# A trailing block of unread matmuls of several shapes and dtypes after the last FFN's output stores

A Trainium2 kernel in Tile, reviewed for correctness before it was run.

## The reference

~~~python
import jax, jax.numpy as jnp
from jax import lax
import numpy as np
D_MODEL = 1024
BATCH = 1
SEQ = 256
DEPTH = 2
N_MIXERS = 2
N_A = (DEPTH + 1) // 2
N_B = DEPTH // 2
EPS = 1e-6
A_HEADS = 4
A_DQK = D_MODEL // 8
A_DV = D_MODEL // 4
A_CHUNK = 64
A_TOK = 2 * A_HEADS * A_DQK + 2 * A_HEADS * A_DV + 2 * A_HEADS
B_HEADS = 16
B_KV_HEADS = 2
B_GROUP = B_HEADS // B_KV_HEADS
B_HD = D_MODEL // 16
B_WINDOW = 128
B_BLOCK = 128
B_TOK = (B_HEADS + 2 * B_KV_HEADS) * B_HD
ROT_DIM = B_HD // 4
ROPE_THETA = 500000.0
N_MEM = 256
M_HEADS = 4
M_HD = D_MODEL // 8
M_Q = M_HEADS * M_HD
A_IN = A_TOK + M_Q
B_IN = B_TOK + M_Q
A_OUT = A_HEADS * A_DV + M_Q
B_OUT = B_HEADS * B_HD + M_Q
D_FF = 256 * ((8 * D_MODEL // 3 + 255) // 256)
kernel_name = 'hybrid_mlstm_swa_sink_memxattn_macaron'
def rms_norm(x, g):
    xf = x.astype(jnp.float32)
    y = xf * lax.rsqrt(jnp.mean(xf * xf, axis=-1, keepdims=True) + EPS)
    return (y * g.astype(jnp.float32)).astype(x.dtype)
def swiglu(x, w_in, w_out):
    gate, up = jnp.split(x @ w_in, 2, axis=-1)
    return (jax.nn.silu(gate) * up) @ w_out
def rope_tables(positions):
    inv_freq = ROPE_THETA ** (-jnp.arange(0, ROT_DIM, 2, dtype=jnp.float32) / ROT_DIM)
    ang = positions.astype(jnp.float32)[..., None] * inv_freq
    return jnp.cos(ang), jnp.sin(ang)
def apply_partial_rope(x, cos, sin):
    half = ROT_DIM // 2
    x1, x2, rest = x[..., :half], x[..., half:ROT_DIM], x[..., ROT_DIM:]
    c, s = cos[:, :, None, :], sin[:, :, None, :]
    return jnp.concatenate([x1 * c - x2 * s, x2 * c + x1 * s, rest], axis=-1)
def mlstm_chunkwise(q, k, v, i_pre, logf):
    bsz, nh, t, dk = q.shape
    dv = v.shape[-1]
    nc = t // A_CHUNK
    def chunks(a):
        a = a.reshape(a.shape[:2] + (nc, A_CHUNK) + a.shape[3:])
        return jnp.moveaxis(a, 2, 0)
    causal = jnp.tril(jnp.ones((A_CHUNK, A_CHUNK), dtype=bool))
    def step(carry, inp):
        c_st, n_st, m_st = carry
        qc, kc, vc, ic, fc = inp
        b = jnp.cumsum(fc, axis=-1)
        log_d = b[..., :, None] - b[..., None, :] + ic[..., None, :]
        log_d = jnp.where(causal, log_d, -jnp.inf)
        m_inter = b + m_st[..., None]
        m_t = jnp.maximum(m_inter, jnp.max(log_d, axis=-1))
        s = jnp.einsum('bhjd,bhsd->bhjs', qc, kc) * jnp.exp(log_d - m_t[..., None])
        inter = jnp.exp(m_inter - m_t)
        num = (jnp.einsum('bhjs,bhsv->bhjv', s, vc)
               + inter[..., None] * jnp.einsum('bhjd,bhvd->bhjv', qc, c_st))
        den = jnp.sum(s, axis=-1) + inter * jnp.einsum('bhjd,bhd->bhj', qc, n_st)
        h = num / jnp.maximum(jnp.abs(den), jnp.exp(-m_t))[..., None]
        b_last = b[..., -1]
        log_w = b_last[..., None] - b + ic
        m_new = jnp.maximum(b_last + m_st, jnp.max(log_w, axis=-1))
        w = jnp.exp(log_w - m_new[..., None])
        decay = jnp.exp(b_last + m_st - m_new)
        c_new = decay[..., None, None] * c_st + jnp.einsum('bhsv,bhsd->bhvd', w[..., None] * vc, kc)
        n_new = decay[..., None] * n_st + jnp.einsum('bhs,bhsd->bhd', w, kc)
        return (c_new, n_new, m_new), h
    init = (jnp.zeros((bsz, nh, dv, dk), jnp.float32),
            jnp.zeros((bsz, nh, dk), jnp.float32),
            jnp.zeros((bsz, nh), jnp.float32))
    xs = (chunks(q * dk ** -0.5), chunks(k), chunks(v), chunks(i_pre), chunks(logf))
    _, hs = lax.scan(step, init, xs)
    return jnp.moveaxis(hs, 0, 2).reshape(bsz, nh, t, dv)
def mlstm_heads(tok, gate_b, h_norm_g):
    bsz, t, _ = tok.shape
    o1 = A_HEADS * A_DQK
    o2 = 2 * o1
    o3 = o2 + A_HEADS * A_DV
    o4 = o3 + A_HEADS * A_DV
    f32 = jnp.float32
    q = tok[..., :o1].reshape(bsz, t, A_HEADS, A_DQK).transpose(0, 2, 1, 3).astype(f32)
    k = tok[..., o1:o2].reshape(bsz, t, A_HEADS, A_DQK).transpose(0, 2, 1, 3).astype(f32)
    v = tok[..., o2:o3].reshape(bsz, t, A_HEADS, A_DV).transpose(0, 2, 1, 3).astype(f32)
    o_gate = jax.nn.sigmoid(tok[..., o3:o4].astype(f32))
    gates = tok[..., o4:].astype(f32) + gate_b.astype(f32)
    i_pre = gates[..., :A_HEADS].transpose(0, 2, 1)
    logf = jax.nn.log_sigmoid(gates[..., A_HEADS:]).transpose(0, 2, 1)
    h = mlstm_chunkwise(q, k, v, i_pre, logf).transpose(0, 2, 1, 3)
    h = rms_norm(h, h_norm_g.reshape(A_HEADS, A_DV)).reshape(bsz, t, A_HEADS * A_DV)
    return (h * o_gate).astype(tok.dtype)
def swa_heads(tok, cos, sin, q_norm_g, k_norm_g, sinks):
    bsz, t, _ = tok.shape
    f32 = jnp.float32
    nq = B_HEADS * B_HD
    nk = B_KV_HEADS * B_HD
    q = tok[..., :nq].reshape(bsz, t, B_HEADS, B_HD).astype(f32)
    k = tok[..., nq:nq + nk].reshape(bsz, t, B_KV_HEADS, B_HD).astype(f32)
    v = tok[..., nq + nk:].reshape(bsz, t, B_KV_HEADS, B_HD).astype(f32)
    q = apply_partial_rope(rms_norm(q, q_norm_g), cos, sin) * B_HD ** -0.5
    k = apply_partial_rope(rms_norm(k, k_norm_g), cos, sin)
    nb = t // B_BLOCK
    qb = q.reshape(bsz, nb, B_BLOCK, B_KV_HEADS, B_GROUP, B_HD)
    kb = k.reshape(bsz, nb, B_BLOCK, B_KV_HEADS, B_HD)
    vb = v.reshape(bsz, nb, B_BLOCK, B_KV_HEADS, B_HD)
    def band(a):
        prev = jnp.concatenate([jnp.zeros_like(a[:, :1]), a[:, :-1]], axis=1)
        return jnp.moveaxis(jnp.concatenate([prev, a], axis=2), 1, 0)
    qi = jnp.arange(B_BLOCK)[:, None]
    kj = jnp.arange(2 * B_BLOCK)[None, :]
    diff = B_BLOCK + qi - kj
    in_window = (diff >= 0) & (diff < B_WINDOW)
    sink = sinks.astype(f32).reshape(B_KV_HEADS, B_GROUP)[None, :, :, None, None]
    def block(args):
        n, qn, kn, vn = args
        valid = in_window & ((n * B_BLOCK - B_BLOCK + kj) >= 0)
        s = jnp.einsum('bqhgd,bkhd->bhgqk', qn, kn)
        s = jnp.where(valid, s, -jnp.inf)
        m = jnp.maximum(jnp.max(s, axis=-1, keepdims=True), sink)
        p = jnp.exp(s - m)
        denom = jnp.sum(p, axis=-1, keepdims=True) + jnp.exp(sink - m)
        return jnp.einsum('bhgqk,bkhd->bqhgd', p / denom, vn)
    out = lax.map(block, (jnp.arange(nb), jnp.moveaxis(qb, 1, 0), band(kb), band(vb)))
    return jnp.moveaxis(out, 0, 1).reshape(bsz, t, nq).astype(tok.dtype)
def memory_heads(xq, mem_k, mem_v, q_norm_g, k_norm_g):
    bsz, t, _ = xq.shape
    f32 = jnp.float32
    q = rms_norm(xq.reshape(bsz, t, M_HEADS, M_HD).astype(f32), q_norm_g)
    k = rms_norm(mem_k.astype(f32), k_norm_g)
    s = jnp.einsum('bthd,bmhd->bhtm', q, k) * M_HD ** -0.5
    p = jax.nn.softmax(s, axis=-1)
    o = jnp.einsum('bhtm,bmhd->bthd', p, mem_v.astype(f32))
    return o.reshape(bsz, t, M_Q).astype(xq.dtype)
def setup_inputs(seed: int = 0) -> dict:
    key = jax.random.key(seed)
    ks = jax.random.split(key, 32)
    f32 = jnp.float32
    def normal(k, shape, scale):
        return jax.random.normal(k, shape, f32) * scale
    def gain(k, shape):
        return 1.0 + 0.05 * jax.random.normal(k, shape, f32)
    x = normal(ks[0], (BATCH, SEQ, D_MODEL), 1.0)
    mem = normal(ks[1], (BATCH, N_MEM, D_MODEL), 1.0)
    start = jax.random.randint(ks[2], (BATCH, 1), 0, 4096, dtype=jnp.int32)
    positions = start + jnp.arange(SEQ, dtype=jnp.int32)[None, :]
    i_bias = normal(ks[3], (N_A, A_HEADS), 0.1)
    f_bias = jnp.linspace(3.0, 6.0, A_HEADS, dtype=f32)[None, :] + normal(ks[4], (N_A, A_HEADS), 0.1)
    return {
        'x': x,
        'mem': mem,
        'positions': positions,
        'mem_norm_g': gain(ks[5], (D_MODEL,)),
        'mem_w_kv': normal(ks[6], (D_MODEL, 2 * M_Q), D_MODEL ** -0.5),
        'ffn1_norm_g': gain(ks[7], (DEPTH, D_MODEL)),
        'ffn1_w_in': normal(ks[8], (DEPTH, D_MODEL, 2 * D_FF), D_MODEL ** -0.5),
        'ffn1_w_out': normal(ks[9], (DEPTH, D_FF, D_MODEL), 0.5 * D_FF ** -0.5),
        'mix_norm_g': gain(ks[10], (DEPTH, D_MODEL)),
        'ffn2_norm_g': gain(ks[11], (DEPTH, D_MODEL)),
        'ffn2_w_in': normal(ks[12], (DEPTH, D_MODEL, 2 * D_FF), D_MODEL ** -0.5),
        'ffn2_w_out': normal(ks[13], (DEPTH, D_FF, D_MODEL), 0.5 * D_FF ** -0.5),
        'xa_q_norm_g': gain(ks[14], (DEPTH, M_HD)),
        'xa_k_norm_g': gain(ks[15], (DEPTH, M_HD)),
        'a_w_in': normal(ks[16], (N_A, D_MODEL, A_IN), D_MODEL ** -0.5),
        'a_gate_b': jnp.concatenate([i_bias, f_bias], axis=-1),
        'a_h_norm_g': gain(ks[17], (N_A, A_HEADS * A_DV)),
        'a_w_out': normal(ks[18], (N_A, A_OUT, D_MODEL), 0.5 * A_OUT ** -0.5),
        'b_w_in': normal(ks[19], (N_B, D_MODEL, B_IN), D_MODEL ** -0.5),
        'b_q_norm_g': gain(ks[20], (N_B, B_HD)),
        'b_k_norm_g': gain(ks[21], (N_B, B_HD)),
        'b_sinks': normal(ks[22], (N_B, B_HEADS), 0.5),
        'b_w_out': normal(ks[23], (N_B, B_OUT, D_MODEL), 0.5 * B_OUT ** -0.5),
    }
def reference(x, mem, positions, mem_norm_g, mem_w_kv, ffn1_norm_g, ffn1_w_in, ffn1_w_out,
              mix_norm_g, ffn2_norm_g, ffn2_w_in, ffn2_w_out, xa_q_norm_g, xa_k_norm_g,
              a_w_in, a_gate_b, a_h_norm_g, a_w_out,
              b_w_in, b_q_norm_g, b_k_norm_g, b_sinks, b_w_out):
    bsz, n_mem, _ = mem.shape
    mem_kv = rms_norm(mem, mem_norm_g) @ mem_w_kv
    mem_k = mem_kv[..., :M_Q].reshape(bsz, n_mem, M_HEADS, M_HD)
    mem_v = mem_kv[..., M_Q:].reshape(bsz, n_mem, M_HEADS, M_HD)
    cos, sin = rope_tables(positions)
    for i in range(DEPTH):
        j = i // N_MIXERS
        x = x + 0.5 * swiglu(rms_norm(x, ffn1_norm_g[i]), ffn1_w_in[i], ffn1_w_out[i])
        hn = rms_norm(x, mix_norm_g[i])
        if i % N_MIXERS == 0:
            proj = hn @ a_w_in[j]
            y_tok = mlstm_heads(proj[..., :A_TOK], a_gate_b[j], a_h_norm_g[j])
            xq = proj[..., A_TOK:]
            w_out = a_w_out[j]
        else:
            proj = hn @ b_w_in[j]
            y_tok = swa_heads(proj[..., :B_TOK], cos, sin, b_q_norm_g[j], b_k_norm_g[j], b_sinks[j])
            xq = proj[..., B_TOK:]
            w_out = b_w_out[j]
        y_mem = memory_heads(xq, mem_k, mem_v, xa_q_norm_g[i], xa_k_norm_g[i])
        x = x + jnp.concatenate([y_tok, y_mem], axis=-1) @ w_out
        x = x + 0.5 * swiglu(rms_norm(x, ffn2_norm_g[i]), ffn2_w_in[i], ffn2_w_out[i])
    return x
_drawn_inputs = setup_inputs
def setup_inputs(seed=0):
    import zlib
    import numpy as np
    out = dict(_drawn_inputs(seed))
    spreads = {}
    factors = {'mem_norm_g': 8.0,
     'ffn1_norm_g': 3.611,
     'ffn2_norm_g': 4.008,
     'xa_q_norm_g': 8.0,
     'xa_k_norm_g': 8.0,
     'a_h_norm_g': 5.228,
     'b_q_norm_g': 23.267,
     'b_k_norm_g': 26.895,
     'b_sinks': 64.0}
    for name, (base, spread) in spreads.items():
        noise = np.random.default_rng([zlib.crc32(name.encode()), seed]).standard_normal(out[name].shape)
        drawn = base * np.exp(spread * noise) if base else spread * noise
        out[name] = __import__('jax').numpy.asarray(drawn.astype(out[name].dtype))
    for name, factor in factors.items():
        out[name] = (out[name] * factor).astype(out[name].dtype)
    return out
~~~

## The kernel before

This version passed the check below.

Parts that the change does not touch are left out, as marked.

~~~python
import math
from contextlib import ExitStack
import numpy as np
import concourse.bass as bass
import concourse.tile as tile
from concourse import mybir
from concourse._compat import with_exitstack
F32 = mybir.dt.float32
F32R = mybir.dt.float32r
BF16 = mybir.dt.bfloat16
I32 = mybir.dt.int32
AF = mybir.ActivationFunctionType
ALU = mybir.AluOpType
AX = mybir.AxisListType
PSUM = bass.MemoryType.PSUM
P = 128
T = 256
D = 1024
FF = 2816
EPS = 1e-6
NEG = -1e30
ROT = 16
THETA = 500000.0
C_ID, C_FREQ, C_MASK, C_END = 0, 128, 136, 392
# ... lines 25 to 38 left out
WARM = 9
AHEAD = 5
LEAD = 0.4
NEAR = 2
GATED = 264
HOP = 0.04
POLL = 0.6
MEM_TILES = [(0, 1, 0, 1), (0, 1, 1, 1), (0, 1, 2, 2), (1, 1, 0, 2), (1, 1, 2, 2)]
FIRST = len(MEM_TILES)
MEM_TILES += [(k, 2, q, 2) for k in (2, 4, 6) for q in (0, 2)]
class Weave:
    def __init__(self):
        self.now, self.live, self.seq, self.stream, self.later = 0.0, [], 0, None, set()
        self.clock = {"dve": 0.0, "act": 0.0, "pool": 0.0, "dma": 0.0}
    def spawn(self, chain, t=None, pe=False):
        self.live.append([self.now + 0.32 if t is None else t, pe, self.seq, chain])
        self.seq += 1
# ... lines 56 to 96 left out
class Job:
# ... lines 98 to 103 left out
    def dve(self, n=8, dep=True):
        return self.use("dve", 0.07 + n * 0.00104, dep)
    def act(self, n=8, total=False, dep=True):
        return self.use("act", 0.13 + n * 0.0008 + 0.09 * total, dep)
    def pool(self):
# ... lines 109 to 114 left out
def tile_trunk(ctx: ExitStack, tc: tile.TileContext, a, out):
    nc = tc.nc
    seq = [0]
    def mk(pool, shape, dt, tag):
        seq[0] += 1
        return pool.tile(shape, dt, tag=tag, name=f"{tag}_{seq[0]}")
    def pool(name, bufs, **kw):
        return ctx.enter_context(tc.tile_pool(name=name, bufs=bufs, **kw))
# ... lines 123 to 127 left out
    xlp = pool("xlp", 4)
    up = pool("up", 30)
    mk(pool("gap0", 1), [P, 16], F32, "gap0")
    wrp = pool("wrp", 5)
# ... lines 132 to 153 left out
    def unit(dt):
        return mk(up, [P, 2, T], dt, "u")
    def tmp():
        return mk(tp, [P, 2, T], F32, "t")
# ... lines 158 to 162 left out
    def empty():
        return sum(t <= wv.now for t in free_banks.values())
    class Bank:
        def __init__(self):
            self.i = min(free_banks, key=free_banks.get)
            del free_banks[self.i]
            self.t = mk(pbs[self.i], [P, 512], F32, f"bank{self.i}")
        def free(self, t=0.0):
            free_banks[self.i] = wv.come(t)
    def main_banks(n, spare=1):
        def ready():
            reserved[0] = 0 if empty() >= n + spare else n + spare
            return reserved[0] == 0
        return ready
    def room(j, n, first=False):
        yield (j.t,)
        while empty() < n + (0 if first else reserved[0]):
# ... lines 180 to 218 left out
    class Stream:
        RAW = 5
# ... lines 221 to 243 left out
        def round(self, i):
            shape, j = self.plan[i][1], Job(wv, self.landed[i])
            self.hi[i] = self.split(whp[self.side[i]], f"wh{self.side[i]}", shape)
            nc.scalar.copy(self.hi[i], self.raw[i])
            self.cast[i] = j.act(shape[1] * shape[2])
# ... lines 249 to 252 left out
        def rest(self, i):
            shape, j = self.plan[i][1], Job(wv, self.cast[i])
            self.lo[i] = self.split(wlp[self.side[i]], f"wl{self.side[i]}", shape)
            tt(out=self.lo[i], in0=self.raw[i], in1=self.hi[i].bitcast(F32), op=ALU.subtract)
            self.subbed[i] = j.dve(shape[1] * shape[2])
            wv.come(j.t + HOP)
        def fill(self):
            moved = True
            while moved:
                moved = False
                i = len(self.raw)
                if i < len(self.plan) and (i < FIRST + self.RAW or i - self.RAW < len(self.lo)):
# ... lines 265 to 300 left out
    KG = [(0, 4), (4, 4), (8, 4), (12, 4), (16, 4), (20, 2)]
    OUT_A = [8, 9, 10, 11, 0, 1, 2, 3, 4, 5], [6, 7]
    OUT_B = [0, 1, 2, 3, 8, 9, 10, 11, 4, 5], [6, 7]
# ... lines 304 to 356 left out
    A_PAIR, A_REST = (2048, 2304), (3072, 2560, 2816, 3336, 0, 512, 256, 768, 1024, 1280, 1536, 1792)
    A_BOTH = (2048, 2304, 2560, 2816, 0, 512, 256, 768)
    B_PAIR, B_REST = (1024, 0), (256, 1280, 1536, 512, 768)
# ... lines 360 to 369 left out
    def mm(ps, lhsT, rhs, start, stop):
        nc.tensor.matmul(ps, lhsT, rhs, start=start, stop=stop, skip_group_check=True)
        wv.now += 0.1135
    def mm3(ps, wh, wl, xh, xl, start, stop):
        mm(ps, wh, xh, start, False)
        mm(ps, wh, xl, False, False)
        mm(ps, wl, xh, False, stop)
    def mmf(ps, lhsT, rhs, n, start=True, stop=True):
        nc.tensor.matmul(ps, lhsT, rhs, start=start, stop=stop, skip_group_check=True)
        wv.now += max(0.213, n * 0.00168)
    def transpose(ps, src):
        k = src.shape[0]
        nc.tensor.transpose(ps, src, ident[:k, :k])
        wv.now += 0.107
    def split_plain(j, src, hi, lo, n, after=None):
# ... lines 385 to 388 left out
    def split_rows(j, src, scales, dst):
        n = src.shape[2]
        for h in range(2):
            act(dst[0][:, h], src[:, h], AF.Copy, scale=scales[:, h:h + 1])
            j.act(n, False, h == 0)
        yield j.t
        for h in range(2):
# ... lines 396 to 403 left out
    class Norm:
        def __init__(self, gi, rows=True, half=True, cols=False):
            self.gi, self.rows, self.half, self.cols, self.rc = gi, rows, half, cols, None
            self.done, self.t, self.squares = False, 0.0, 0
            self.late, self.clear = False, lambda: True
            self.ez, self.ezt = None, 0.0
            self.xT, self.xh, self.xl, self.there = [None] * 4, [None] * 4, [None] * 4, [1e9] * 4
        def has(self, *c2):
            return lambda: all(self.there[c] <= wv.now for c in c2)
        def ready(self):
            return self.done
        def put(self, j, c2, xn):
            hi, lo = mk(xhp, [P, 2, T], F32R, "xh"), mk(xlp, [P, 2, T], F32R, "xl")
            for m in range(2):
                act(hi[:, m], xn[:, m], AF.Copy, scale=g(self.gi + 2 * c2 + m))
                j.act(T, False, m == 0)
            yield j.t
            for m in range(2):
                stt(out=lo[:, m], in0=xn[:, m], scalar=g(self.gi + 2 * c2 + m), in1=hi[:, m].bitcast(F32),
                    op0=ALU.mult, op1=ALU.subtract)
                j.dve(T, m == 0)
            self.xh[c2], self.xl[c2], self.xT[c2], self.there[c2] = hi, lo, xn, wv.come(j.t)
            if c2 < 3:
                yield max(j.t, wv.now + 1.0)
# ... lines 428 to 448 left out
        def finish(self, j):
# ... lines 450 to 457 left out
            yield from room(j, 1, first=True)
            b = Bank()
            if not self.rows:
                for h in range(2):
# ... lines 462 to 523 left out
    class Group:
        def __init__(self, x, rows=False):
            self.b, self.x, self.rows = Bank(), x, rows
            self.ps = halves(self.b.t)
        def part(self, kh):
            yield self.x.has(2 * kh, 2 * kh + 1)
            yield ws.ready()
            wh, wl = ws.take()
            for m in range(2):
                ms = slice(m * P, (m + 1) * P)
                for k in range(4):
                    kc = kh * 4 + k
                    h, l = self.x.xh[kc // 2][:, kc % 2], self.x.xl[kc // 2][:, kc % 2]
                    if self.rows:
                        mm3(self.ps[:, m], h[:, ms], l[:, ms], wh[:, k], wl[:, k],
                            start=kc == 0 and m == 0, stop=kc == 7)
                    else:
                        mm3(self.ps[:, m], wh[:, k, ms], wl[:, k, ms], h, l,
                            start=kc == 0 and m == 0, stop=kc == 7)
                    if k % 2 == 1 and (m, k) != (1, 3):
# ... lines 544 to 585 left out
            for h in range(2):
                tt(out=dst[:, h].rearrange("p (m d) -> p m d", m=n), in0=src[h].rearrange("p (m d) -> p m d", m=n),
                   in1=u[:, 8 + n * h:8 + n * (h + 1)].unsqueeze(2).to_broadcast([P, n, hd]), op=ALU.mult)
                j.dve(n * hd)
            return
        tt(out=dst.rearrange("p h (m d) -> p h m d", m=n), in0=src.rearrange("p h (m d) -> p h m d", m=n),
           in1=u[:, 8:8 + 2 * n].rearrange("p (h m) -> p h m", h=2).unsqueeze(3).to_broadcast([P, 2, n, hd]),
           op=ALU.mult)
        j.dve(2 * n * hd)
    def turn(rows):
        b = Bank()
        for m in range(2):
            for h in range(2):
                transpose(b.t[:, m * T + h * P:m * T + (h + 1) * P], rows[:, h, m * P:(m + 1) * P])
        return b
    x0 = Norm(G_F1)
    remembered = set()
    x0.clear = lambda: len(remembered) == 4
    def memory():
        ws.fill()
        act(warm, ones, AF.Silu)
        bank = Bank()
        for i in range(WARM):
            nc.tensor.matmul(bank.t, nc.const_aps.tensor(1.0, [P, P], BF16), nc.const_aps.tensor(1.0, [P, 512], BF16),
                             start=True, stop=True, skip_group_check=True)
        bank.free()
        norm = Norm(G_MEM, rows=False)
        mh, ml = [unit(F32R) for _ in range(4)], [unit(F32R) for _ in range(4)]
        split = set()
        def part(c2, m):
            while ("mem", c2, m) not in arrival:
                yield wv.now + POLL
            j = Job(wv, arrival[("mem", c2, m)])
            yield j.t
            gc = first[:, T + 2 * c2 + m:T + 2 * c2 + m + 1]
            src = memT[c2][:, m] if c2 + m > 0 else first[:, :T]
            while c2 + m == 1 and len(ws.hi) < 2:
                yield wv.now + POLL
            act(mh[c2][:, m], src, AF.Copy, scale=gc)
            t = j.act(T)
            if c2 + m > 0:
                yield t
            stt(out=ml[c2][:, m], in0=src, scalar=gc, in1=mh[c2][:, m].bitcast(F32),
                op0=ALU.mult, op1=ALU.subtract)
            j.dve(T)
            split.add(2 * c2 + m)
        def squares():
            j = Job(wv)
            for c2 in range(4):
                yield max(j.t, wv.now + 1.0)
                yield from norm.square(j, c2, memT[c2] if c2 > 0 else [first[:, :T], memT[0][:, 1]])
            yield from norm.finish(j)
        gs = [Bank() for _ in range(4)]
        def ahead(c2):
            while ("x", c2) not in arrival:
                yield wv.now + POLL
            j = Job(wv, arrival[("x", c2)])
            yield j.t
            yield from x0.put(j, c2, xT[c2])
        for kc in range(8):
            wv.spawn(part(kc // 2, kc % 2), 0.0)
        started = set()
        for k0, nk, q0, nq in MEM_TILES:
            qs = tuple(range(q0, q0 + nq))
            yield lambda: all(kc in split for kc in range(k0, k0 + nk))
            yield ws.ready()
            wh, wl = ws.take()
            for i in range(3):
                for q in qs:
                    cs = slice((q - qs[0]) * T, (q - qs[0] + 1) * T)
                    for m in range(2):
                        for k in range(nk):
                            kc = k0 + k
                            x = (mh, ml)[i == 1][kc // 2][:, kc % 2, m * P:(m + 1) * P]
                            mm(halves(gs[q].t)[:, m], x, (wh, wl)[i == 2][:, k, cs],
                               q not in started, i == 2 and kc == 7)
                            started.add(q)
                yield
            ws.drop()
            yield
            if (k0, qs) == (2, (0, 1)):
                wv.spawn(squares())
            if (k0, qs) == (4, (0, 1)):
                for c2 in range(4):
                    wv.spawn(ahead(c2), wv.now + 1.5 * c2)
        hsc = head_scales(norm, P, False)
        def keys(i):
            j = Job(wv)
            raw, kr = unit(F32), tmp()
            nc.scalar.copy(raw, halves(gs[i].t))
            yield j.act(2 * T)
            gs[i].free(j.t)
            yield from head_norm(j, kr, raw, 2, norm, hsc)
            yield from room(j, 1)
            b = turn(kr)
            yield j.pe(0.03)
            yield from split_plain(j, halves(b.t), kT[i][0], kT[i][1], 2 * T)
            b.free(j.t)
            remembered.add(i)
        def values(i):
            j = Job(wv)
            yield from norm.wait(j)
            cs = slice(i * 256, (i + 1) * 256)
            yield from split_rows(j, halves(gs[2 + i].t), norm.rc, [v[:, :, cs] for v in vM])
            gs[2 + i].free(j.t)
            remembered.add(2 + i)
        for i in range(2):
            wv.spawn(keys(i))
            wv.spawn(values(i))
    def ffn(x, nxt=None, mid=None):
        hh, hl, there = [None] * 11, [None] * 11, [1e9] * 11
        def hidden(gi, bs):
            j = Job(wv)
            yield from x.wait(j)
            t = tmp()
            for m in range(2):
                tt(out=t[:, m], in0=bs[m].t[:, :T], in1=x.rb, op=ALU.mult)
                j.dve(T, m == 0)
            yield j.t
            act(t, t, AF.Silu)
            yield j.act(2 * T)
            for m in range(2):
                tt(out=t[:, m], in0=t[:, m], in1=bs[m].t[:, T:], op=ALU.mult)
                j.dve(T, m == 0)
                bs[m].free(j.t)
            if nxt is None:
                tt(out=t, in0=t, in1=pair(x.hrb), op=ALU.mult)
                j.dve(2 * T)
            yield j.t
            hi, lo = unit(F32R), unit(F32R)
            yield from split_plain(j, t, hi, lo, 2 * T)
            hh[gi], hl[gi], there[gi] = hi, lo, wv.come(j.t)
        for gi in range(11):
            yield main_banks(2)
            bs = [Bank(), Bank()]
            for kh in range(2):
                yield x.has(2 * kh, 2 * kh + 1)
                x.late = x.late or (gi, kh) == (1, 1)
                for part in range(2):
                    yield ws.ready()
                    wh, wl = ws.take()
                    for m in range(2):
                        for k in range(4):
                            kc = kh * 4 + k
                            mm3(bs[m].t[:, part * T:(part + 1) * T],
                                wh[:, k, m * P:(m + 1) * P], wl[:, k, m * P:(m + 1) * P],
                                x.xh[kc // 2][:, kc % 2], x.xl[kc // 2][:, kc % 2],
                                start=kc == 0 and part == 0, stop=kc == 7)
                            if k % 2 == 1 and (m, k) != (1, 3):
                                yield
                    ws.drop()
                    yield
            wv.spawn(hidden(gi, bs))
            if mid is not None and gi == 5:
                wv.spawn(mid())
        def products(ps, m, kg, wt, start):
            ms = slice(m * P, (m + 1) * P)
            for k in range(kg[1]):
                kc = kg[0] + k
                yield lambda: there[kc // 2] <= wv.now
                mm3(ps, wt[0][:, k, ms], wt[1][:, k, ms], hh[kc // 2][:, kc % 2], hl[kc // 2][:, kc % 2],
                    start=kc == 0 and start, stop=kc == 21)
                if k % 2 == 1 and k + 1 < kg[1]:
                    yield
        def result(b, c2):
            j = Job(wv)
            xn = unit(F32)
            if nxt is None:
                tt(out=xn, in0=halves(b.t), in1=x.xT[c2], op=ALU.add)
                b.free(j.t)
                yield j.dve(2 * T)
                nc.scalar.dma_start(out[:, 2 * c2:2 * c2 + 2], xn)
                return
            t = tmp()
            tt(out=t, in0=halves(b.t), in1=pair(x.hrb), op=ALU.mult)
            j.dve(2 * T)
            b.free(j.t)
            tt(out=xn, in0=t, in1=x.xT[c2], op=ALU.add)
            yield j.dve(2 * T)
            yield from nxt.put(j, c2, xn)
        for c2 in range(4):
            if nxt is None and c2 == 3:
                yield ws.ready(6)
                wts = [ws.take() for _ in KG]
                y = tmp()
                for m in range(2):
                    yield main_banks(1)
                    b = Bank()
                    for kg, wt in zip(KG, wts):
                        yield from products(b.t[:, :T], m, kg, wt, True)
                        yield
                    for h, eng in enumerate((nc.sync, nc.scalar)):
                        hs = slice(h * P, (h + 1) * P)
                        tt(out=y[:, m, hs], in0=b.t[:, hs], in1=x.xT[c2][:, m, hs], op=ALU.add)
                        eng.dma_start(out[:, 2 * c2 + m, hs], y[:, m, hs])
                return
            yield main_banks(1)
            b = Bank()
            for kg in KG:
                yield ws.ready()
                wt = ws.take()
                for m in range(2):
                    yield from products(b.t[:, m * T:(m + 1) * T], m, kg, wt, m == 0)
                    yield
                ws.drop()
            wv.spawn(result(b, c2))
    class Heads:
        def __init__(self, exps):
            self.h, self.l, self.done, self.exps = [None] * 6, [None] * 6, {}, exps
        def exp(self):
            self.exps -= 1
            if self.exps == 0:
                table("silu_and_others")
        def tiles(self, i):
            if self.h[i] is None:
                self.h[i], self.l[i] = unit(F32R), unit(F32R)
            return self.h[i], self.l[i]
        def has(self, *kcs):
            return lambda: all(self.done.get(kc, 1e9) <= wv.now for kc in kcs)
    def cross(src, banks, gi, layer, x, scales, ys, clear=lambda: True):
        j = Job(wv)
        qn = unit(F32)
        yield from head_norm(j, qn, src, 2, x, scales)
        for b in banks:
            b.free(j.t)
        yield from room(j, 1)
        b = turn(qn)
        yield j.pe(0.03)
        qT = [unit(F32R) for _ in range(2)]
        act(qT[0], halves(b.t), AF.Copy, scale=gqk[:, layer:layer + 1])
        yield j.act(2 * T)
        stt(out=qT[1], in0=halves(b.t), scalar=gqk[:, layer:layer + 1], in1=qT[0].bitcast(F32),
            op0=ALU.mult, op1=ALU.subtract)
        j.dve(2 * T)
        b.free(j.t)
        def head(m):
            hd, j = gi * 2 + m, Job(wv)
            hi, lo = ys.tiles(4 + gi)
            while not clear():
                yield wv.now + POLL
            yield from room(j, 1)
            s = Bank()
            for h in range(2):
                q = [t[:, m, h * P:(h + 1) * P] for t in qT]
                mm3(s.t[:, h * T:(h + 1) * T], q[0], q[1], kT[gi][0][:, m], kT[gi][1][:, m], True, True)
            yield j.pe(0.0)
            sv, c, p = halves(s.t), col(), unit(F32)
            nc.vector.tensor_reduce(out=c[:, 2:4], in_=sv, axis=AX.X, op=ALU.max, negate=True)
            yield j.dve(2 * T)
            for h in range(2):
                act(p[:, h], sv[:, h], AF.Exp, bias=c[:, 2 + h:3 + h], accum_out=c[:, 4 + h:5 + h])
                j.act(T, True, h == 0)
            s.free(j.t)
            ys.exp()
            yield j.t
            nc.vector.reciprocal(c[:, 6:8], c[:, 4:6])
            j.dve()
            tt(out=p, in0=p, in1=c[:, 6:8].unsqueeze(2).to_broadcast([P, 2, T]), op=ALU.mult)
            j.dve(2 * T)
            yield from room(j, 1)
            tps = Bank()
            for mc in range(2):
                for h in range(2):
                    transpose(tps.t[:, mc * T + h * P:mc * T + (h + 1) * P], p[:, h, mc * P:(mc + 1) * P])
            yield j.pe(0.03)
            pT = [unit(F32R) for _ in range(2)]
            yield from split_plain(j, halves(tps.t), pT[0], pT[1], 2 * T)
            tps.free(j.t)
            yield from room(j, 1)
            o = Bank()
            for mc in range(2):
                v = [t[:, mc, hd * P:(hd + 1) * P] for t in vM]
                mm3(o.t[:, :T], v[0], v[1], pT[0][:, mc], pT[1][:, mc], mc == 0, mc == 1)
            yield j.pe(0.0)
            yield from split_plain(j, o.t[:, :T], hi[:, m], lo[:, m], T)
            o.free(j.t)
            ys.done[8 + hd] = wv.come(j.t)
        for m in range(2):
            wv.spawn(head(m), j.t, True)
    def out_proj(x, ys, nxt, order):
        first_, late = order
        yield ys.has(first_[0])
        bs = []
        def flat(wt):
            return [w.rearrange("p a b -> p (a b)") for w in wt]
        def one(kc, wt, m, start, stop):
            ms = slice(m * P, (m + 1) * P)
            mm3(bs[m // 2].t[:, (m % 2) * T:(m % 2 + 1) * T], wt[0][:, ms], wt[1][:, ms],
                ys.h[kc // 2][:, kc % 2], ys.l[kc // 2][:, kc % 2], start=start and m % 2 == 0, stop=stop)
        def result(c2):
            j = Job(wv)
            xn = unit(F32)
            tt(out=xn, in0=halves(bs[c2].t), in1=x.xT[c2], op=ALU.add)
            yield j.dve(2 * T)
            bs[c2].free(j.t)
            yield from nxt.put(j, c2, xn)
        for i, kc in enumerate(first_):
            yield ys.has(kc)
            yield ws.ready()
            wt = flat(ws.take())
            for m in range(8):
                if len(bs) == m // 2:
                    yield main_banks(1, 0)
                    bs.append(Bank())
                one(kc, wt, m, i == 0, False)
                if m % 2 == 1 and m < 7:
                    yield
            ws.drop()
            yield
        yield ys.has(*late)
        yield ws.ready(2)
        wts = [flat(ws.take()) for _ in late]
        for c2 in range(4):
            for m in (2 * c2, 2 * c2 + 1):
                for i, kc in enumerate(late):
                    one(kc, wts[i], m, False, i == len(late) - 1)
                if m % 2 == 0:
                    yield
            if c2 == 3:
                ws.drop(2)
            wv.spawn(result(c2))
            yield
    def mixer_a(x, nxt):
        table("natural_log_exp_and_others")
        ys = Heads(8)
        og, qk, sd, st = {}, {}, {}, {}
        rows = unit(F32)[:, :, :36]
        nc.vector.memset(rows, 0.0)
        Job(wv).dve(72)
        def out_gate(i, gr):
            j = Job(wv)
            yield from x.wait(j)
            t = unit(F32)
            tt(out=t, in0=gr.ps, in1=pair(x.rb), op=ALU.mult)
            j.dve(2 * T)
            gr.b.free(j.t)
            while "gates" not in st:
                yield max(j.t, wv.now + POLL)
            yield j.t
            if not og:
                table("sigmoid_and_others")
            act(t, t, AF.Sigmoid)
            j.act(2 * T)
            og[i] = t
            if len(og) == 4:
                table("natural_log_exp_and_others")
        yield main_banks(2)
        gs = [Group(x), Group(x)]
        for kh in range(2):
            for gr in gs:
                yield from gr.part(kh)
        hsc = head_scales(x, P, True)
        yield main_banks(2)
        gbs = [Bank(), Bank()]
        for k0 in range(0, 8, 2):
            yield ws.ready()
            wh, wl = ws.take()
            for m in range(2):
                ms = slice(m * P, (m + 1) * P)
                for k in range(2):
                    kc = k0 + k
                    mm3(gbs[m].t[:, :GATED], x.xh[kc // 2][:, kc % 2, ms], x.xl[kc // 2][:, kc % 2, ms],
                        wh[:, k], wl[:, k], start=kc == 0, stop=kc == 7)
                if m == 0:
                    yield
            ws.drop()
            yield
        def gates():
            j = Job(wv)
            yield from x.wait(j)
            for h in range(2):
                act(rows[:, h].rearrange("p (s c) -> p s c", c=4)[:, 0:9:8],
                    gbs[h].t[:, :8].rearrange("p (s c) -> p s c", s=2), AF.Copy, scale=x.rc[:, h:h + 1])
                j.act()
            st["read"] = True
            yield from room(j, 1)
            b = Bank()
            for h in range(2):
                transpose(b.t[:36, h * P:(h + 1) * P], rows[:, h])
            yield j.pe(0.03)
            gt = [unit(F32) for _ in range(4)]
            ipre, fpre, ab, bc, gg, one = (gt[i // 2][0:4, i % 2] for i in range(6))
            ae = gt[3][:, 0]
            av, em = ae[0:4], ae[32:36]
            nc.vector.memset(ae, 0.0)
            j.dve(T)
            nc.vector.memset(one, 1.0)
            nc.scalar.copy(ipre, b.t[0:4, :T])
            j.act(T)
            nc.scalar.copy(fpre, b.t[32:36, :T])
            yield j.act(T)
            b.free(j.t)
            nc.vector.tensor_scalar(ipre, ipre, gbias[:, 0:1], None, op0=ALU.add)
            nc.vector.tensor_scalar(fpre, fpre, gbias[:, 1:2], None, op0=ALU.add)
            stt(out=ab, in0=fpre, scalar=-1.0, in1=fpre, op0=ALU.mult, op1=ALU.max)
            for _ in range(4):
                j.dve(T)
            yield j.t
            act(ab, ab, AF.Exp, scale=-1.0)
            j.act(T)
            act(ab, ab, AF.Ln, bias=1.0)
            yield j.act(T)
# ... lines 988 to 998 left out
            for i in range(2):
                nc.gpsimd.dma_start(gb[i], gd[2 * i:2 * i + 2, :].partition_broadcast(P))
            st["gb"], st["at"] = gb, j.t + 9.0
            act(em, em, AF.Exp, scale=-1.0)
            st["gates"] = j.act(T)
            acol = mk(gp, [P, 16], F32, "acol")
            yield from room(j, 1)
            b = Bank()
            for h in range(2):
                transpose(b.t[:, h * P:(h + 1) * P], ae[:, h * P:(h + 1) * P])
# ... lines 1009 to 1012 left out
            b.free(j.t)
            st["acol"], st["at"] = acol, max(st["at"], j.t)
        def first_queries():
            while "read" not in st:
                yield wv.now + POLL
            yield from cross([b.t[:, 8:GATED] for b in gbs], gbs, 0, 0, x, hsc, ys, lambda: len(og) == 4)
# ... lines 1019 to 1022 left out
        for i in range(2, 4):
            yield main_banks(1)
            gr = Group(x)
            yield from gr.all()
            wv.spawn(out_gate(i, gr))
        yield main_banks(1)
        gr = Group(x, rows=True)
        yield from gr.all()
        wv.spawn(cross(gr.ps, [gr.b], 1, 0, x, hsc, ys, lambda: len(og) == 4))
        def decay(hd):
            j = Job(wv)
            while "acol" not in st or len(og) < 4:
                yield wv.now + POLL
            j.t = max(j.t, st["at"])
            yield j.t
            row, acol = st["gb"][hd // 2][:, hd % 2], st["acol"]
            d = unit(F32).rearrange("p a b -> p (a b)")
            tt(out=d[:, :T], in0=maskd, in1=row, op=ALU.subtract)
# ... lines 1041 to 1052 left out
            yield from room(j, 1)
            s = Bank()
            mm3(s.t[:, :T], k[0][:, :P], k[1][:, :P], q[0], q[1], True, True)
            mm3(s.t[:, T:384], k[0][:, P:], k[1][:, P:], q[0][:, P:], q[1][:, P:], True, True)
# ... lines 1057 to 1079 left out
        for gi in (0, 2, 1, 3):
            yield main_banks(1)
            gr = Group(x)
            yield from gr.all()
# ... lines 1084 to 1088 left out
        def numerators(hd, gr):
# ... lines 1090 to 1095 left out
            for i in range(2):
                for h in range(2):
                    nc.vector.memset(v[i][h][:, T:].bitcast(F32), 1.0 - i)
                    j.dve(8, False)
            for h in range(2):
                act(v[0][h][:, :T], gr.ps[:, h], AF.Copy, scale=x.rc[:, h:h + 1])
                j.act(T, False, h == 0)
            yield j.t
            for h in range(2):
# ... lines 1105 to 1112 left out
            yield from room(j, 2)
            bs = [Bank(), Bank()]
            nps = [b.t for b in bs]
            for o, cs, h, start, stop in ((0, slice(0, P), 0, True, True), (1, slice(P, T), 0, True, False),
                                          (1, slice(T, 384), 1, False, True)):
                mm3(nps[o][:, :T + 2], d[0][:, cs], d[1][:, cs], v[0][h], v[1][h], start, stop)
            summed.append(hd)
# ... lines 1120 to 1126 left out
            stt(out=c[:, 4:6], in0=c[:, 0:2], scalar=-1.0, in1=c[:, 0:2], op0=ALU.mult, op1=ALU.max)
            emc = st["acol"][:, 8:16].rearrange("p (h e) -> p h e", h=2)[:, :, hd]
            tt(out=c[:, 4:6], in0=c[:, 4:6], in1=emc, op=ALU.max)
            nc.vector.reciprocal(c[:, 6:8], c[:, 4:6])
# ... lines 1131 to 1160 left out
        for hd in range(4):
            yield main_banks(1)
            gr = Group(x, rows=True)
            yield from gr.all()
# ... lines 1165 to 1219 left out
    def mixer_b(x, nxt):
        table("natural_log_exp_and_others")
        ys = Heads(12)
        st = {}
        hsx, hsq, hsk = head_scales(x, P, True), head_scales(x, 64, True), head_scales(x, 64, False)
        def keys(gr):
            j = Job(wv)
# ... lines 1227 to 1244 left out
            b.free(j.t)
            st.update(kd=kd, vr=vr, at=j.t)
        def v22(x4):
            return x4.rearrange("p (h e) -> p h e", h=2)
# ... lines 1249 to 1262 left out
        BLOCKS = ((0, slice(0, P)), (1, slice(P, 384)))
        def group(gi, qr):
            j = Job(wv)
            while "at" not in st:
                yield wv.now + POLL
            j.t = max(j.t, st["at"])
            yield from room(j, 4)
            kd, vr, jh = st["kd"], st["vr"], gi // 2
            hi, lo = ys.tiles(gi)
            es = [slice(e * 64, (e + 1) * 64) for e in range(2)]
            bs = [[Bank(), Bank()] for _ in range(2)]
            for m in range(2):
                for cs, qs, ks in ((slice(0, P), slice(0, P), slice(0, P)), (slice(P, 384), slice(P, T), slice(0, T))):
                    for e in range(2):
                        nc.tensor.matmul(bs[m][e].t[:, cs], qr[es[e], m, qs], kd[es[e], jh, ks],
                                         start=cs.start == 0, stop=True, skip_group_check=True)
                    wv.now += (cs.stop - cs.start) * 0.0017
            yield j.pe(0.4)
# ... lines 1281 to 1286 left out
            yield from room(j, 1)
            b = Bank()
            js = slice(jh * 64, (jh + 1) * 64)
            for i, cs, src in ((0, slice(0, T), slice(0, T)), (1, slice(P, T), slice(T, 384))):
                for m in range(2):
                    for e in range(2):
                        nc.tensor.matmul(b.t[es[e], m * T + cs.start:m * T + cs.stop], vr[:, i, js],
                                         pTs[2 * gi + m][e][:, src], start=i + m == 0, stop=i == 1,
                                         skip_group_check=True)
                    wv.now += (cs.stop - cs.start) * 0.0017
            yield j.pe(0.35)
# ... lines 1298 to 1301 left out
        def weights(ch, bs, turned, pTs):
# ... lines 1303 to 1337 left out
            yield from room(j, 2)
            pTs[ch], bs = [], [Bank(), Bank()]
            for e in range(2):
                for i in range(3):
# ... lines 1342 to 1349 left out
            turned[ch] = j.t
        yield main_banks(2)
        g0, g1 = Group(x, rows=True), Group(x, rows=True)
        for kh in range(2):
# ... lines 1354 to 1357 left out
        for gi in (1, "x0", "x1", 2, 3):
            yield main_banks(1)
            gr = Group(x, rows=True)
            yield from gr.all()
# ... lines 1362 to 1367 left out
    def program():
        yield from memory()
        x1, x2, x3 = Norm(G_MIX, half=False, cols=True), Norm(G_F2), Norm(G_F1 + 8)
        x4, x5 = Norm(G_MIX + 8, rows=False), Norm(G_F2 + 8)
        yield from ffn(x0, x1, late_constants)
        yield from mixer_a(x1, x2)
# ... lines 1374 to 1384 left out
def gain_columns(v):
    cols = [v[n].reshape(-1, P) for n in ("mem_norm_g", "ffn1_norm_g", "mix_norm_g", "ffn2_norm_g",
                                          "xa_q_norm_g", "xa_k_norm_g", "a_h_norm_g")]
    cols += [np.tile(v[n].reshape(1, 64), (1, 2)) for n in ("b_q_norm_g", "b_k_norm_g")]
    return np.ascontiguousarray(np.concatenate(cols).T)
_WHOLE = ("positions", "ffn1_w_in", "ffn1_w_out", "ffn2_w_in", "ffn2_w_out",
          "a_w_in", "a_gate_b", "a_w_out", "b_w_in", "b_q_norm_g", "b_k_norm_g", "b_sinks", "b_w_out")
def kernel(**inputs):
    import concourse.bacc as _bacc
    from concourse.bass_utils import run_bass_kernel_spmd as _run
    nc = _bacc.Bacc("TRN2", target_bir_lowering=False, num_devices=1)
    v = {n: np.ascontiguousarray(x) for n, x in inputs.items()}
    con, mask = constants()
# ... lines 1398 to 1403 left out
    for name, x in ins.items():
        arrays[f"in_{name}_dram"] = x
        aps[name] = nc.dram_tensor(f"in_{name}_dram", x.shape, mybir.dt.from_np(x.dtype), kind="ExternalInput").ap()
    out = nc.dram_tensor("out_0_dram", (P, D // P, T), F32, kind="ExternalOutput").ap()
    aps["gd"] = nc.dram_tensor("gd_dram", (4, T), F32, kind="Internal").ap()
# ... lines 1409 to 1413 left out
~~~

## The change

After the last feed-forward layer has stored its output, the new `trailing` generator issues a long series of matmuls on operands that are already resident. The operands are the last norm's split activations, the last four-chunk output weight tiles, and a bf16 copy of one of each. The series sweeps the moving width, swaps the stationary and moving roles, alternates two PSUM banks, and compares float32r with bf16. Runs of fourteen per configuration let the steady cost of each form be read off the timeline, while the layer's result is stored as before.

~~~diff
--- before.py
+++ after.py
@@ -777,8 +777,9 @@
                     for h, eng in enumerate((nc.sync, nc.scalar)):
                         hs = slice(h * P, (h + 1) * P)
                         tt(out=y[:, m, hs], in0=b.t[:, hs], in1=x.xT[c2][:, m, hs], op=ALU.add)
                         eng.dma_start(out[:, 2 * c2 + m, hs], y[:, m, hs])
+                yield from trailing(x, wts)
                 return
             yield main_banks(1)
             b = Bank()
             for kg in KG:
@@ -788,8 +789,55 @@
                     yield from products(b.t[:, m * T:(m + 1) * T], m, kg, wt, m == 0)
                     yield
                 ws.drop()
             wv.spawn(result(b, c2))
+    def trailing(x, wts):
+        yield main_banks(2)
+        b, b2 = Bank(), Bank()
+        flat = "p a b -> p (a b)"
+        ub = mk(up, [P, 2, 2 * T], BF16, "u")
+        nc.vector.tensor_copy(ub[:, 0], x.xh[0].rearrange(flat).bitcast(F32))
+        nc.vector.tensor_copy(ub[:, 1], wts[0][0].rearrange(flat)[:, :512].bitcast(F32))
+        ub = ub.rearrange(flat)
+        xh, xl = [t.rearrange(flat) for t in x.xh], [t.rearrange(flat) for t in x.xl]
+        wh, wl = [w[0].rearrange(flat) for w in wts], [w[1].rearrange(flat) for w in wts]
+        def go(out_, l, r):
+            nc.tensor.matmul(out_, l, r, start=False, stop=True, skip_group_check=True)
+            wv.now += 0.2
+        def st(w, i):
+            return w[i % 4][:, (i % 3) * P:(i % 3 + 1) * P]
+        N = 14
+        for i in range(N):
+            go(b.t[:, :256], st(wh, i), xh[i % 4][:, :256])
+        for i in range(N):
+            go(b.t, st(wh, i), xh[i % 4])
+        for i in range(N):
+            go(b.t[:, :256], st(wl, i), xh[i % 4][:, :256])
+            go(b2.t, st(wh, i), xh[i % 4])
+        for i in range(N):
+            go(b2.t[:, 256:], st(wl, i), xh[i % 4][:, :256])
+            go(b2.t, st(wh, i), xh[i % 4])
+        for i in range(N):
+            go(b.t[:, :128], st(wh, i), xh[i % 4][:, :128])
+        for n in (192, 224, 240, 248, 252, 260, 384):
+            for i in range(N):
+                go(b.t[:, :n], st(wh, i), xh[i % 4][:, :n])
+        for i in range(N):
+            go(b.t, xh[i % 4][:, (i % 3) * P:(i % 3 + 1) * P], wh[i % 4][:, 512:1024])
+        for i in range(N):
+            go(b.t[:, :256], xh[i % 4][:, (i % 3) * P:(i % 3 + 1) * P], wh[i % 4][:, 512:768])
+        for i in range(N):
+            go(b.t, xh[i % 4][:, (i % 3) * P:(i % 3 + 1) * P], xl[i % 4])
+        for i in range(N):
+            go(b.t, st(wl, i), wh[i % 4][:, 512:1024])
+        for i in range(N):
+            go(b.t[:, :256], ub[:, (i % 4) * P:(i % 4 + 1) * P], ub[:, 512:768])
+        for i in range(N):
+            go(b.t, ub[:, (i % 4) * P:(i % 4 + 1) * P], ub[:, 512:1024])
+        for i in range(N):
+            go(b2.t, st(wh, i), xh[i % 4])
+            go(b.t, st(wl, i), xh[i % 4])
+        yield
     class Heads:
         def __init__(self, exps):
             self.h, self.l, self.done, self.exps = [None] * 6, [None] * 6, {}, exps
         def exp(self):
~~~

## The check

The check is the build for the chip, then a run in the instruction-level simulator with its race detector on. The run must end, and the outputs must be finite and agree with the reference within bounds. The ways it can end:

A. it passes
B. a data race: two accesses to the same memory (SBUF, PSUM or DRAM) that nothing orders, a PSUM bank conflict among them
C. a semaphore race: a wait that different increments can meet, or an increment or clear that is not ordered with a wait and can change what the wait sees
D. deadlock or hang: instructions wait on each other for ever, whether the build finds the cycle, the simulator stops, or the run times out
E. NaN or inf turns up in an output or on the way
F. wrong values: finite, but they differ from the reference by more than the check allows
G. a read of memory that was never written or still holds another tile's data, or an access out of bounds
H. the build refuses the kernel: no space, an operand or instruction that the hardware rules do not allow, or a check of the builder such as low-precision accumulation
I. the chip stops the program with an error

## The review, before the run

**PSUM contents of `b` and `b2` (least trusted).** Every call uses `go`, which issues `nc.tensor.matmul(out_, l, r, start=False, stop=True, skip_group_check=True)`. No matmul in either bank has `start=True`.

In the older code each bank tile opens with a start, for example `start=kc == 0 and part == 0`. A later half's first matmul then finds its written-bits clear and overwrites. Here the bits are whatever the bank's previous tile left.

The Trainium skill's PSUM page says that such a matmul adds where the bit is set and overwrites where it is clear. So the first `go(b.t[:, :256], ...)` probably adds to an old FFN or attention result.

- NaN: by the last FFN all eight banks have been cycled through full-width `[P, 512]` uses, such as `bs[m].t[:, part * T:(part + 1) * T]`. The old data should be finite. A few hundred added products of activations and weights stay finite too.
- Effect on results: nothing reads `b` or `b2`, so the sums cannot reach `out`.
- Refusal: the open question is whether the simulator counts the implicit accumulate as a read of an earlier tile's bytes. The matmul names the bank only as its output, and `skip_group_check=True` turns off the group check. No line of the kernel settles this, because every older bank begins with a start.

**Bank count.** The two `b` banks of the `c2 == 3` branch are never freed, so six of eight remain once `result` and `hidden` have released theirs. `main_banks(2)` needs 2 + 1 = 3. The wait is satisfiable, and the slot handover is ordered by the old tile's release. A bank that is written and never read has a precedent in the `WARM` loop.

**SBUF slot for `ub`.** `[P, 2, 2 * T]` in BF16 is 2048 bytes per partition, the same as `unit(F32)`. Counting conservatively, 22 `hh`/`hl` tiles, 4 `x.xT`, 3 `result` tiles and `ub` make 30, which equals `up`'s 30. Even with fewer free, every earlier accessor precedes `ub` in program order and depends on nothing in `trailing`. No slot cycle exists.

**Operand lifetime.** `x` is `x5`, the last norm, so no later `xh` or `xl` tile takes its slots. `wts` holds six taken tiles that are not dropped, and the last FFN's final column block is the end of the weight plan. Both stay valid.

**Shapes.**
- `wh[0..3]` and `wl[0..3]` come from four-chunk groups: 4 × 256 = 1024 columns. `512:1024`, `512:768` and `st`'s maximum of 384 fit.
- The two-chunk sixth tile is flattened but never indexed, since `i % 4` stops at 3.
- `xh` and `xl` flatten to 512 columns, and the largest slice is 512.
- `ub` flattens to 1024.
- Every output is at most 512 fp32 columns, one bank, and widths match operand for operand. `b2.t[:, 256:]` is 256 wide against `[:, :256]`.

**Dtypes.** The hi and lo tiles already feed float32r matmuls in both roles, as `Group.part` with `rows` shows. `ub` is bf16 on both sides, like the warm-up. The copies read through `.bitcast(F32)`, as elsewhere. All swept widths are even.

**Ordering.** The two `tensor_copy` instructions write `ub` before PE reads it, and the framework derives the semaphore. Only PE touches `b` and `b2`, so no cross-engine bank conflict arises. There are no hand-written semaphores. The output adds and DMAs of the `c2 == 3` branch read `y`, their own banks and `x.xT`, none of which `trailing` writes.

**Termination.** There are 22 runs of 14, or 308 matmuls, followed by one bare `yield`. This is finite and small. `trailing` is defined in the enclosing function before the generator runs, so the name resolves.

**Numerics.** No instruction that contributes to `out` changes.

Chances: A 63%, B 2%, C 1%, D 3%, E 6%, F 1%, G 16%, H 7%, I 1%.

Forecast: A

## The result

The version read memory that it had not written, or went out of bounds.

~~~text
RuntimeError: Attempt to read data for psum tensor bank3_1849_12750 (id: 237) accessed memory that's potentially conflicting with
  - bank3_1756_11828 (line 120, id: 229)
~~~

## The repair

A later version passed the same check. Against the failing version:

~~~diff
--- before.py
+++ after.py
@@ -794,24 +794,26 @@
         yield main_banks(2)
         b, b2 = Bank(), Bank()
         flat = "p a b -> p (a b)"
         ub = mk(up, [P, 2, 2 * T], BF16, "u")
         nc.vector.tensor_copy(ub[:, 0], x.xh[0].rearrange(flat).bitcast(F32))
         nc.vector.tensor_copy(ub[:, 1], wts[0][0].rearrange(flat)[:, :512].bitcast(F32))
         ub = ub.rearrange(flat)
         xh, xl = [t.rearrange(flat) for t in x.xh], [t.rearrange(flat) for t in x.xl]
         wh, wl = [w[0].rearrange(flat) for w in wts], [w[1].rearrange(flat) for w in wts]
-        def go(out_, l, r):
-            nc.tensor.matmul(out_, l, r, start=False, stop=True, skip_group_check=True)
+        def go(out_, l, r, start=False):
+            nc.tensor.matmul(out_, l, r, start=start, stop=True, skip_group_check=True)
             wv.now += 0.2
         def st(w, i):
             return w[i % 4][:, (i % 3) * P:(i % 3 + 1) * P]
         N = 14
+        go(b.t, st(wh, 0), xh[0], True)
+        go(b2.t, st(wh, 1), xh[1], True)
         for i in range(N):
             go(b.t[:, :256], st(wh, i), xh[i % 4][:, :256])
         for i in range(N):
             go(b.t, st(wh, i), xh[i % 4])
         for i in range(N):
             go(b.t[:, :256], st(wl, i), xh[i % 4][:, :256])
             go(b2.t, st(wh, i), xh[i % 4])
         for i in range(N):
             go(b2.t[:, 256:], st(wl, i), xh[i % 4][:, :256])
~~~

## Which parts matter

Each of these was run through the same check:

- only the part of the repair at lines 803 to 804 (from `def go(out_, l, r):`) of the failing version: read memory that it had not written, or went out of bounds, as before

## Why

**The fault.** `trailing` takes two new bank tiles with `b, b2 = Bank(), Bank()`. It then sends every matmul through `go`, whose body is `nc.tensor.matmul(out_, l, r, start=False, stop=True, skip_group_check=True)`. No call opens either tile with a start. The first call is `go(b.t[:, :256], st(wh, i), xh[i % 4][:, :256])`, and the first on the other tile is `go(b2.t, st(wh, i), xh[i % 4])`.

**Why that is a read.** The Trainium skill's PSUM page says that a matmul without the first-of-group flag adds where the written-bit is set and overwrites where it is clear. An add needs the old contents. The bits belong to the physical bank, so giving the bank to a new tile does not clear them.

**Why the bits are set.** The banks have been used many times before `trailing` runs. In the last FFN, the loop over `gi` fills both halves of its banks through `bs[m].t[:, part * T:(part + 1) * T]`. The column blocks before the last do the same through `b.t[:, m * T:(m + 1) * T]`. Each of those groups starts once and then sets the bits of all 512 columns. Once freed, such a bank keeps its bits and its old bytes.

**How the message arises.**
1. An earlier tile, `bank3_1756_11828`, was written and freed.
2. `Bank()` in `trailing` gave bank 3 to a new tile, `bank3_1849_12750`.
3. The first matmul on that tile to reach columns with a set bit tried to add to them.
4. Those bytes still belonged to the earlier tile, so the simulator refused the read.

Nothing in `trailing` reads `b` or `b2` as an operand. The only reads of these tiles are the matmuls' own accumulations, which fits the words "Attempt to read data for psum tensor".

**What the repair does.** `go(b.t, st(wh, 0), xh[0], True)` and `go(b2.t, st(wh, 1), xh[1], True)` open each bank with a full-width start. Each clears the bank's bits and overwrites all 512 columns, so every later `start=False` call adds to data the same tile wrote. This cures the stale accumulation and does not merely silence the check. `skip_group_check=True` remains.

The change to `go`, an argument `start=False` passed on as `start=start`, only makes those two calls possible. Run alone, it failed as before. That is expected, because with its default value every existing call is unchanged. The two opening calls are therefore the active part. They were not run without the new argument, and they could not execute without it, since `go` would accept only three arguments.

The bf16 tile `ub`, the swept widths and the swapped roles are unchanged in the version that passed, so none of them is the cause.

**What is not settled.** The message names bank 3 but does not show whether that is `b` or `b2`. Opening only one of the two was not run; by the same rule the other would be expected to be refused too. A narrower opening start was not run either.

## On a chip

The output would very likely be unharmed on a chip: by the skill's PSUM page such a matmul adds to stale partial sums with no error, and by the code nothing reads `b` or `b2` into `out`. The same pattern in a bank that is read afterwards would give silently wrong numbers. No chip run is shown.

## The review in hindsight

The review found the right lines, ranked them first and gave G 16%, but forecast A. The step that went wrong is "the open question is whether the simulator counts the implicit accumulate as a read of an earlier tile's bytes", followed by "No line of the kernel settles this". It left this open and leaned towards a bank named only as an output not being read.

Its own paragraph already held the answer. It stated that the matmul "adds where the bit is set", and adding takes the old value as an input. It also noted that all eight banks had seen full-width uses, so set bits in the columns addressed were to be expected. The two together make the first `go` on a reused bank a read of another tile's bytes.

The `WARM` loop was cited as a precedent for an unread bank, but that loop has `start=True`. It is a precedent for leaving a result unread, not for leaving out the start. The remark "nothing reads `b` or `b2`" answered whether `out` could change, which is a different question from whether the access is allowed.

## What to carry to other kernels

Treat a matmul with `start=False` as a read of its output, and for each bank and 32-partition quadrant that a new PSUM tile uses find the first matmul and check that it starts the group. A bank handed to a new tile keeps the old written-bits and bytes, so without the start the matmul adds onto another tile's data wherever a bit is set. This holds for dummy or measuring matmuls whose result nobody uses, because the accumulation itself is the illegal read. A full-width start on each bank, ahead of the accumulating series, was enough here.
